# A change to a kernel

A Trainium2 kernel in Tile. Each change is traced through the code before it is run; then its result is given, and at the end why.

## The inputs

From the reference program:

~~~python
D_MODEL = 1024
BATCH = 1
SEQ = 1024
DEPTH = 1
HEAD_DIM = 64
DIL_PAIRS = ((128, 1), (512, 4), (2048, 16))
N_DIL_GROUPS = len(DIL_PAIRS)
HEADS_PER_DIL_GROUP = 4
N_DIL_HEADS = N_DIL_GROUPS * HEADS_PER_DIL_GROUP
DIL_WIDTH = N_DIL_HEADS * HEAD_DIM
DIL_OUT_WIDTH = HEADS_PER_DIL_GROUP * HEAD_DIM
N_FOX_HEADS = 8
FOX_WIDTH = N_FOX_HEADS * HEAD_DIM
FOX_BLOCK = 128
N_BRANCHES = 2
D_FF = -(-8 * D_MODEL // (3 * 256)) * 256
RMS_EPS = 1e-6
NEG_INF = -1e30
ATTN_SCALE = HEAD_DIM ** -0.5
IN_COLS = 3 * DIL_WIDTH + 3 * FOX_WIDTH + N_FOX_HEADS + N_BRANCHES * D_MODEL
kernel_name = 'hybrid_dilated_fox_gated_block'
_drawn_inputs = setup_inputs
def setup_inputs(seed: int = 0) -> dict:
    key = jax.random.key(seed)
    ks = jax.random.split(key, 13)
    f32 = jnp.float32
    def dense(k, shape, fan_in, gain=1.0):
        return jax.random.normal(k, shape, f32) * (gain * fan_in ** -0.5)
    return {
        'x': jax.random.normal(ks[0], (BATCH, SEQ, D_MODEL), f32),
        'norm_mix_g': 1.0 + 0.01 * jax.random.normal(ks[1], (DEPTH, D_MODEL), f32),
        'w_in': dense(ks[2], (DEPTH, D_MODEL, IN_COLS), D_MODEL),
        'b_fgt': jax.random.uniform(ks[3], (DEPTH, N_FOX_HEADS), f32, 1.0, 4.0),
        'b_gate': 0.01 * jax.random.normal(ks[4], (DEPTH, N_BRANCHES * D_MODEL), f32),
        'w_dil_out': dense(ks[5], (DEPTH, DIL_OUT_WIDTH, D_MODEL), DIL_OUT_WIDTH),
        'w_fox_out': dense(ks[6], (DEPTH, FOX_WIDTH, D_MODEL), FOX_WIDTH),
        'w_out': dense(ks[7], (DEPTH, D_MODEL, D_MODEL), D_MODEL),
        'norm_ffn_g': 1.0 + 0.01 * jax.random.normal(ks[8], (DEPTH, D_MODEL), f32),
        'w_ffn_in': dense(ks[9], (DEPTH, D_MODEL, 2 * D_FF), D_MODEL),
        'w_ffn_down': dense(ks[10], (DEPTH, D_FF, D_MODEL), D_FF),
        'norm_final_g': 1.0 + 0.01 * jax.random.normal(ks[11], (D_MODEL,), f32),
    }
def setup_inputs(seed=0):
    import zlib
    import numpy as np
    out = dict(_drawn_inputs(seed))
    spreads = {}
    factors = {'norm_mix_g': 8.0, 'b_gate': 30.178, 'norm_ffn_g': 34.111, 'norm_final_g': 31.996}
    for name, (base, spread) in spreads.items():
        noise = np.random.default_rng([zlib.crc32(name.encode()), seed]).standard_normal(out[name].shape)
        drawn = base * np.exp(spread * noise) if base else spread * noise
        out[name] = __import__('jax').numpy.asarray(drawn.astype(out[name].dtype))
    for name, factor in factors.items():
        out[name] = (out[name] * factor).astype(out[name].dtype)
    return out
~~~

## The kernel

This version passes the check below. Parts that the changes do not touch are left out, as marked.

~~~python
from contextlib import ExitStack
import concourse.bass as bass
import concourse.tile as tile
from concourse import bass_isa, mybir
from concourse.masks import make_identity
from concourse._compat import with_exitstack
F32 = mybir.dt.float32
F32R = mybir.dt.float32r
I32 = mybir.dt.int32
AF = mybir.ActivationFunctionType
ALU = mybir.AluOpType
PSUM = bass.MemoryType.PSUM
P = 128
D = 1024
S = 1024
KT = D // P
NT = S // P
HALF = 512
DH = 64
SCALE = DH ** -0.5
EPS = 1e-6
DIL_W = 768
FOX_W = 512
# ... lines 24 to 26 left out
DFF = 2816
NFF = DFF // P
NEG = -1e30
BIG = 1e33
SLOPES = [2.0 ** (-8.0 * k / 12.0) for k in range(1, 13)]
class Pair:
    def __init__(self, hi, lo):
        self.hi, self.lo = hi, lo
    def __getitem__(self, idx):
        return Pair(self.hi[idx], self.lo[idx])
@with_exitstack
def layer_kernel(
# ... lines 39 to 53 left out
):
# ... lines 55 to 57 left out
    def pool_of(name, bufs, side="left"):
        return tc.tile_pool(name=name, bufs=bufs, side=side, reuse_waits="tile")
    wpool = ctx.enter_context(tc.tile_pool(name="wpool", bufs=2))
    cpool = ctx.enter_context(tc.tile_pool(name="cpool", bufs=1))
    small = ctx.enter_context(tc.tile_pool(name="small", bufs=4))
    right = ctx.enter_context(tc.tile_pool(name="right", bufs=1, side="right")).tile([P, 88], F32, name="right")
    nc.gpsimd.memset(right[:], 0.0)
    h_ctx = pool_of("hpool", 1)
    hpool = h_ctx.__enter__()
    psd = ctx.enter_context(tc.tile_pool(name="psd", bufs=6, space=PSUM))
    psf = ctx.enter_context(tc.tile_pool(name="psf", bufs=2, space=PSUM))
    dpool = ctx.enter_context(tc.tile_pool(name="dpool", bufs=1, space=bass.MemoryType.DRAM))
    o_dram = dpool.tile([6, P, S], F32, name="o_dram")
    uid = [0]
    def nm(s):
        uid[0] += 1
        return f"{s}_{uid[0]}"
    def pd():
        return psd.tile([P, HALF], F32, tag="d", name=nm("pd"))
    def split(hi, lo, src):
        nc.scalar.activation(out=hi, in_=src, func=AF.Copy)
        nc.vector.tensor_tensor(out=lo, in0=src, in1=hi.bitcast(F32), op=ALU.subtract)
    def mm3(psum, w, m, start, stop):
        nc.tensor.matmul(psum, w.hi, m.hi, start=start, stop=False)
        nc.tensor.matmul(psum, w.hi, m.lo, start=False, stop=False)
        last_mm[0] = nc.tensor.matmul(psum, w.lo, m.hi, start=False, stop=stop)
    last_mm = [None]
    last_w = [None]
    def load_w(src, kt, n, tag="w", bufs=2, pool=None, chunk=None, rpool=None, rbufs=2, shared=0, between=None):
        pool = pool or wpool
        row = -(-n // P) * P
        hi = pool.tile([P, kt, row], F32R, tag=tag + "h", name=nm("wh"), bufs=bufs)
        lo = pool.tile([P, kt, row], F32R, tag=tag + "l", name=nm("wl"), bufs=bufs)
        chunk = chunk or n
        for c0 in range(0, n, chunk):
            cs = slice(c0, min(n, c0 + chunk))
            own = rpool and c0 >= shared
            raw = (rpool if own else wpool).tile([P, kt, cs.stop - c0], F32, tag="wr", name=nm("wr"),
                                                 bufs=rbufs if own else 2)
            last_w[0] = nc.sync.dma_start(out=raw[:], in_=src[:, cs].rearrange("(k p) c -> p k c", p=P))
            if between and c0 == chunk:
                between()
            split(hi[:, :, cs], lo[:, :, cs], raw[:])
        return Pair(hi, lo)
    nc.scalar.preload_act_table_set("natural_log_exp_and_others")
    ident = cpool.tile([P, P], F32, name="ident")
    make_identity(nc, ident[:])
    ones = cpool.tile([P, P], F32, name="ones")
    epst = cpool.tile([P, 1], F32, name="epst")
    nc.gpsimd.memset(epst[:], EPS)
    def load_gain(pool, g):
        t = pool.tile([P, D], F32, tag="gain", name=nm("gain"), bufs=1)
        nc.scalar.dma_start(out=t[:], in_=g.broadcast_to([P, D]))
        return t
    def rstd(ss, by_sqrt):
        def tiny(n):
            return small.tile([P, 1], F32, tag=n, name=nm(n))
        y, t, v, r = tiny("y"), tiny("t"), tiny("v"), tiny("r")
        nc.vector.tensor_scalar(out=v[:], in0=ss[:], scalar1=1.0 / D, scalar2=EPS,
                                op0=ALU.mult, op1=ALU.add)
        if by_sqrt:
            nc.scalar.activation(out=t[:], in_=ss[:], func=AF.Sqrt, scale=1.0 / D, bias=epst[:])
# ... lines 120 to 130 left out
    def norm_transpose(xt, gain, hT, col, pool, by_sqrt, bufs=2):
        hn = pool.tile([P, D], F32, tag="hn", name=nm("hn"), bufs=bufs)
        ss = small.tile([P, 1], F32, tag="ss", name=nm("ss"))
# ... lines 134 to 137 left out
        for k0 in range(0, KT, 4):
            pt = psf.tile([P, HALF], F32, tag="f", name=nm("pt"))
# ... lines 140 to 144 left out
    def projT1(w, h2, evac, hh):
        pt = pd()
        for k in range(KT):
            mm3(pt[:], w[:, k], h2[hh][:, k], k == 0, k == KT - 1)
        evac(hh, pt)
    def projT(w, h2, evac, kt=KT):
        pt = [pd(), pd()]
        for k in range(kt):
            for hh in range(2):
                m = h2[hh][:, k]
                nc.tensor.matmul(pt[hh][:], w.hi[:, k], m.hi, start=(k == 0), stop=False)
                nc.tensor.matmul(pt[hh][:], w.hi[:, k], m.lo, start=False, stop=False)
            for hh in range(2):
                m = h2[hh][:, k]
                nc.tensor.matmul(pt[hh][:], w.lo[:, k], m.hi, start=False, stop=(k == kt - 1))
        for hh in range(2):
            evac(hh, pt[hh])
    hT_t = hpool.tile([P, 2, KT, S], F32R, name="hT_t")
    hT_all = Pair(hT_t[:, 0], hT_t[:, 1])
    hT = [hT_all[:, :, hh * HALF:(hh + 1) * HALF] for hh in range(2)]
    g_dram = dpool.tile([2 * KT, P, S], F32, name="g_dram")
    fqk_dram = dpool.tile([2, 4, P, S], F32, name="fqk_dram")
    vf_dram = dpool.tile([NT, P, FOX_W], F32, name="vf_dram")
    dqk_dram = dpool.tile([2, 3, 2, P, S], F32, name="dqk_dram")
    vd_dram = dpool.tile([3, NT, P, 256], F32, name="vd_dram")
    STR = ((1, 4, 8), (1, 8, 8))
    def view(t, r):
        return t.rearrange("p (i r) -> p r i", r=r)
    def ahead(pool, c0, dst, dl=1, sc=1.0):
        pf = [psf.tile([P, HALF], F32, tag="f", name=nm("pf")) for _ in range(2)]
        w = load_w(w_in[:, c0:c0 + P], KT, P)
        for hh in range(2):
            for k in range(KT):
                mm3(pf[hh][:], w[:, k], hT[hh][:, k], k == 0, k == KT - 1)
        n = HALF // dl
        st = pool.tile([P, dl, S // dl], F32, tag="fst", name=nm("fst"), bufs=2)
        for hh in range(2):
            nc.scalar.activation(out=st[:, :, hh * n:(hh + 1) * n], in_=view(pf[hh][:], dl), func=AF.Copy, scale=sc)
        nc.scalar.dma_start(out=dst, in_=st[:].rearrange("p r i -> p (r i)"))
    def dil_cols(u, g, a):
        return a * DIL_W + g * 256 + u * P
    TWOS = [[(0, g, a) for g in range(2)] for a in range(2)]
    BESIDE = [(0, 2, 0), (0, 2, 1)] + [(1, g, a) for g in range(3) for a in range(2)]
    B11, B21 = hT[0][:, :4], hT[0][:, 4:]
    B12, B22 = hT[1][:, :4], hT[1][:, 4:]
    def raw_w(src):
        t = wpool.tile([P, KT, P], F32, tag="wr", name=nm("wr"), bufs=2)
        nc.sync.dma_start(out=t[:], in_=src.rearrange("(k p) c -> p k c", p=P))
        return t
    def pair_of(raw, k=KT, pool=None, tag="w", bufs=2):
        pool = pool or wpool
        w = Pair(pool.tile([P, k, P], F32R, tag=tag + "h", name=nm("wh"), bufs=bufs),
                 pool.tile([P, k, P], F32R, tag=tag + "l", name=nm("wl"), bufs=bufs))
        split(w.hi[:], w.lo[:], raw)
        return w
    def left_side(pool, rg, ru, bufs):
        g1, g2, u1, u2 = rg[:, :4], rg[:, 4:], ru[:, :4], ru[:, 4:]
        A1 = pair_of(rg[:])
        s12 = pool.tile([P, KT, P], F32, tag="s", name=nm("s12"), bufs=2)
        nc.gpsimd.tensor_tensor(out=s12[:, :4], in0=u1, in1=u2, op=ALU.add)
        nc.gpsimd.tensor_tensor(out=s12[:, 4:], in0=s12[:, :4], in1=g1, op=ALU.subtract)
        S12 = pair_of(s12[:], KT, pool, "s12", bufs)
        s34 = pool.tile([P, KT, P], F32, tag="s", name=nm("s34"), bufs=2)
        nc.gpsimd.tensor_tensor(out=s34[:, :4], in0=g1, in1=u1, op=ALU.subtract)
        nc.gpsimd.tensor_tensor(out=s34[:, 4:], in0=g2, in1=s12[:, 4:], op=ALU.subtract)
        S34 = pair_of(s34[:], KT, pool, "s34", 1)
        return A1, S12, S34, pair_of(u2, 4, pool, "a22", 2)
    def prod(bank, a, b, first=False):
        for k in range(4):
            w, m = a[:, k], b[:, k]
            for n, (p, q) in enumerate(((w.hi, m.hi), (w.hi, m.lo), (w.lo, m.hi))):
                last_mm[0] = nc.tensor.matmul(bank[:], p, q, start=first and k == 0 and n == 0,
                                              stop=k == 3 and n == 2, skip_group_check=True)
    def projections(pool, T, c, dst, dls, sc):
        T1, T2, T3, T4 = T
        A1, S12, S34, A22 = left_side(pool, *[raw_w(w_in[:, c0:c0 + P]) for c0 in c], 1)
        b1, b2, b3 = pd(), pd(), pd()
        o1, o2 = [pool.tile([P, dl, S // dl], F32, tag="qo", name=nm("qo"), bufs=3) for dl in dls]
        n1, n2 = [HALF // dl for dl in dls]
        cc, v2, v3 = [pool.tile([P, HALF], F32, tag=n, name=nm(n), bufs=1) for n in ("cc", "v2", "v3")]
        def copy(out, bank, r=1):
            nc.scalar.activation(out=out, in_=view(bank[:], r), func=AF.Copy, scale=sc)
        def join(out, bank, other, r=1):
            p, q = view(bank[:], r), view(other[:], r)
            if sc == 1.0:
                nc.vector.tensor_tensor(out=out, in0=p, in1=q, op=ALU.add)
            else:
                nc.vector.scalar_tensor_tensor(out=out, in0=p, scalar=sc, in1=q, op0=ALU.mult, op1=ALU.add)
        flat = view(cc[:], 1), view(v2[:], 1), view(v3[:], 1)
        prod(b1, A1[:, :4], B11, True)
        copy(flat[0], b1)
        prod(b2, S12[:, 4:], T2, True)
        join(flat[1], b2, cc)
        prod(b1, A1[:, 4:], B21)
        copy(o1[:, :, :n1], b1, dls[0])
        prod(b2, S34[:, :4], T3)
        join(flat[2], b2, cc)
        prod(b3, S12[:, :4], T1, True)
        join(o2[:, :, n2:], b3, v3, dls[1])
        prod(b2, A22, T4)
        join(o2[:, :, :n2], b2, cc, dls[1])
        prod(b3, S34[:, 4:], B22)
        join(o1[:, :, n1:], b3, v2, dls[0])
        for o, d in zip((o2, o1), dst[::-1]):
            nc.gpsimd.dma_start(out=d, in_=o[:].rearrange("p r i -> p (r i)"))
    LAG = 3
# ... lines 251 to 254 left out
    def finish(pool, po, den, o):
        dn = pool.tile([P, HALF], F32, tag="den", name=nm("den"), bufs=1)
        rn = pool.tile([P, HALF], F32, tag="rc", name=nm("rc"), bufs=1)
        nc.scalar.activation(out=rn[:], in_=den[:], func=AF.Ln)
        nc.scalar.activation(out=rn[:], in_=rn[:], func=AF.Exp, scale=-1.0)
        nc.vector.tensor_tensor(out=dn[:], in0=den[:], in1=rn[:], op=ALU.mult)
        nc.vector.scalar_tensor_tensor(out=dn[:], in0=dn[:], scalar=2.0, in1=rn[:],
                                       op0=ALU.subtract, op1=ALU.mult)
        nc.vector.scalar_tensor_tensor(out=o, in0=po[:], scalar=-1.0, in1=dn[:],
                                       op0=ALU.mult, op1=ALU.mult)
    def turns(ops):
        done = []
        for two in zip(*ops[::-1]):
            for o, a, b in two:
                def mm():
                    return nc.tensor.matmul(o, a, b, start=True, stop=True)
                if len(done) < 2:
                    done.append(mm())
                else:
                    with tc.issue_after(done[0].ins), tc.issue_after(done[1].ins):
                        mm()
    lf = cpool.tile([P, NT, 8], F32, name="lf")
    negc = cpool.tile([P, NT, 8], F32, name="negc")
    with pool_of("foxv", 2) as vpool:
        xts = []
        def load_x():
            i = len(xts)
            if i < NT:
                xts.append(vpool.tile([P, D], F32, tag="xt", name=nm("xt"), bufs=4))
                nc.sync.dma_start(out=xts[i][:], in_=x[i * P:(i + 1) * P, :])
# ... lines 285 to 287 left out
        bg = cpool.tile([P, 16], F32, name="bg")
        bf = cpool.tile([P, 8], F32, name="bf")
# ... lines 290 to 295 left out
        def values(i):
            hh, c = divmod(i * P, HALF)
            st = vpool.tile([P, FOX_W], F32, tag="vst", name=nm("vst"), bufs=2)
            n = 256 if i < 2 else FOX_W
            for c0 in range(0, FOX_W, n):
                pv = pd()
                for k in range(KT):
                    mm3(pv[:, :n], hT[hh][:, k, c:c + P], wv[:, k, c0:c0 + n], k == 0, k == KT - 1)
                nc.vector.tensor_copy(st[:, c0:c0 + n], pv[:, :n])
            nc.gpsimd.dma_start(out=vf_dram[i], in_=st[:])
# ... lines 306 to 312 left out
    with pool_of("comb1", 1) as tpool:
        hl = tpool.tile([P, 2, 4, 4, HALF], F32R, name="tT1")
        T1, T2, T3, T4 = T = [Pair(hl[:, 0, i], hl[:, 1, i]) for i in range(4)]
        def form(k0):
            ks = slice(k0, k0 + 2)
            f1, f2, f3, f4 = [wpool.tile([P, 2, HALF], F32, tag=t, name=nm("f"), bufs=2)
                              for t in ("wh", "wh", "wl", "wl")]
            def vec(out, p, q, op=ALU.subtract):
                nc.vector.tensor_tensor(out=out[:], in0=p[:], in1=q[:], op=op)
            def back(out, b):
                vec(out, b.hi[:, ks].bitcast(F32), b.lo[:, ks].bitcast(F32), ALU.add)
            def keep(t, f):
                split(t.hi[:, ks], t.lo[:, ks], f[:])
            back(f3, B11)
            back(f2, B12)
            back(f4, B22)
            vec(f1, f2, f3)
            keep(T1, f1)
            vec(f2, f4, f2)
            keep(T3, f2)
            vec(f4, f4, f1)
            keep(T2, f4)
            back(f3, B21)
            vec(f3, f3, f4)
            keep(T4, f3)
        with pool_of("dilv", 1) as vpool:
            w12 = Pair(*[vpool.tile([P, KT, 512], F32R, name=nm("wv"), bufs=1) for _ in range(2)])
            w0 = Pair(*[vpool.tile([P, KT, 264], F32R, name=nm("wv"), bufs=1) for _ in range(2)])
            for w, cols in ((w0, [(2 * DIL_W, 128, 0), (2 * DIL_W + 128, 128, 128), (FGT0, 8, 256)]),
                            (w12, [(2 * DIL_W + 256 + i * P, P, i * P) for i in range(4)])):
                for c0, n, at in cols:
                    raw = wpool.tile([P, KT, n], F32, tag="wr" if n == P else "wf", name=nm("wr"), bufs=2 if n == P else 1)
                    nc.sync.dma_start(out=raw[:], in_=w_in[:, c0:c0 + n].rearrange("(k p) c -> p k c", p=P))
                    split(w.hi[:, :, at:at + n], w.lo[:, :, at:at + n], raw[:])
            for g0, w, n in ((0, w0, 264), (1, w12, 512)):
                for tt in range(NT):
                    pv = pd()
                    for k in range(KT):
                        st = hT_all[:, k, tt * P:(tt + 1) * P] if g0 == 0 else hT_all[:, k, tt::8]
                        mm3(pv[:, :n], st, w[:, k, :n], k == 0, k == KT - 1)
                    st = vpool.tile([P, 512], F32, tag="vst", name=nm("vst"), bufs=2)
                    m = n // 256 * 256
                    nc.scalar.activation(out=st[:, :m], in_=pv[:, :m], func=AF.Copy)
                    if g0 == 0:
                        nc.vector.tensor_tensor(out=lf[:, tt, :], in0=pv[:, 256:264], in1=bf[:], op=ALU.add)
                        nc.scalar.dma_start(out=vd_dram[0, tt], in_=st[:, :m])
                    else:
                        nc.scalar.dma_start(out=vd_dram[1:3, tt].rearrange("g p c -> p g c"),
                                            in_=st[:].rearrange("p (g c) -> p g c", g=2))
            form(0)
            form(2)
        with pool_of("cums", 1) as cums:
            upper = cums.tile([P, P], F32, name="upper", bufs=1)
            nc.gpsimd.memset(upper[:], 1.0)
            nc.gpsimd.affine_select(out=upper[:], in_=upper[:], compare_op=ALU.is_ge, fill=0.0, base=0,
                                    pattern=[[1, P]], channel_multiplier=-1)
            az = cums.tile([P, NT * 8], F32, name="az", bufs=1)
            u = cums.tile([P, NT * 8], F32, name="u", bufs=1)
            t1 = cums.tile([P, NT * 8], F32, name="t1", bufs=1)
            z = lf[:].rearrange("p a b -> p (a b)")
            nc.vector.tensor_scalar(out=t1[:], in0=z, scalar1=-1.0, scalar2=None, op0=ALU.mult)
            nc.vector.tensor_tensor(out=az[:], in0=z, in1=t1[:], op=ALU.min)
            nc.scalar.activation(out=az[:], in_=az[:], func=AF.Exp)
            nc.vector.tensor_scalar(out=u[:], in0=az[:], scalar1=1.0, scalar2=None, op0=ALU.add)
            nc.vector.tensor_scalar(out=t1[:], in0=u[:], scalar1=-1.0, scalar2=None, op0=ALU.add)
            nc.vector.tensor_tensor(out=az[:], in0=az[:], in1=t1[:], op=ALU.subtract)
            nc.vector.reciprocal(out=t1[:], in_=u[:])
            nc.vector.tensor_tensor(out=az[:], in0=az[:], in1=t1[:], op=ALU.mult)
            nc.scalar.activation(out=u[:], in_=u[:], func=AF.Ln)
            nc.vector.tensor_tensor(out=az[:], in0=az[:], in1=u[:], op=ALU.add)
            nc.vector.scalar_tensor_tensor(out=z, in0=z, scalar=0.0, in1=az[:],
                                           op0=ALU.min, op1=ALU.subtract)
            pc = pd()
            nc.tensor.matmul(pc[:, 0:64], upper[:], z, start=True, stop=True)
            nc.tensor.matmul(pc[:, 64:128], ones[:], z, start=True, stop=True)
            tot = cums.tile([P, NT, 8], F32, name="tot", bufs=1)
            nc.vector.tensor_copy(tot[:], pc[:, 64:128].rearrange("p (a b) -> p a b", a=NT))
            for i in range(1, NT - 1):
                nc.vector.tensor_tensor(out=tot[:, i, :], in0=tot[:, i, :], in1=tot[:, i - 1, :], op=ALU.add)
            nc.vector.tensor_scalar(out=negc[:, 0, :], in0=pc[:, 0:8], scalar1=-1.0, scalar2=None,
                                    op0=ALU.mult)
            nc.vector.scalar_tensor_tensor(out=negc[:, 1:, :],
                                           in0=pc[:, 8:64].rearrange("p (a b) -> p a b", b=8), scalar=-1.0,
                                           in1=tot[:, 0:NT - 1, :], op0=ALU.mult, op1=ALU.subtract)
        with pool_of("proj", 1) as upool:
            for pr in range(0, 4, 2):
                for a in range(2):
                    c0 = FOX0 + a * FOX_W + pr * P
                    projections(upool, T, (c0, c0 + P), [fqk_dram[a, pr + i] for i in range(2)], (1, 1), 1.0)
            for two in TWOS:
                projections(upool, T, [dil_cols(*t) for t in two], [dqk_dram[t] for t in two],
                            [STR[a][g] for u, g, a in two], (SCALE, 1.0)[two[0][2]])
    f_ctx = pool_of("ahead", 1, side="right")
    fpool = f_ctx.__enter__()
    with pool_of("fox", 1) as spool:
        vf = spool.tile([P, NT, 4, 2, DH], F32, name="vf", bufs=1)
        nc.gpsimd.dma_start(out=vf[:].rearrange("p t a b d -> p t (a b d)"), in_=vf_dram.rearrange("t p c -> p t c"))
        def fox_qk(pool, ql, pr):
            qx = [pool.tile([P, S], F32R, tag=f"qx{e}", name=nm("qx"), bufs=1) for e in range(2)]
            kx = [pool.tile([P, S], F32R, tag=f"kx{e}", name=nm("kx"), bufs=1) for e in range(2)]
            for a, xs, sc in ((0, qx, SCALE), (1, kx, 1.0)):
                for e in range(2):
                    raw = pool.tile([P, S], F32, tag="qraw", name=nm("qraw"), bufs=2)
                    for at in half:
                        nc.sync.dma_start(out=raw[at, :], in_=fqk_dram[a, pr, half[e], :])
                    nc.scalar.activation(out=xs[e][:], in_=raw[:], func=AF.Copy, scale=sc)
                    rows = half[e] if a == 0 else half[1 - e]
                    hi = xs[e][rows, :].bitcast(F32)
                    if a == 0:
                        nc.vector.scalar_tensor_tensor(out=ql[e][rows, :], in0=raw[rows, :], scalar=sc, in1=hi,
                                                       op0=ALU.mult, op1=ALU.subtract)
                    else:
                        nc.vector.tensor_tensor(out=xs[e][rows, :], in0=raw[rows, :], in1=hi, op=ALU.subtract)
            return qx, ql, kx
        def fox_scores(pool, qk, h, b):
            qx, ql, kx = qk
            e = h % 2
            nj = 4 * b + 4
            width = [HALF - P * max(0, j - 4 * b) for j in range(nj)]
            off = [sum(width[:j]) for j in range(nj + 1)]
            L = pool.tile([P, off[nj]], F32, tag=f"L{b}", name=nm("L"), bufs=2)
            Mx = pool.tile([P, HALF], F32, tag="Mx", name=nm("Mx"), bufs=4)
            for j in range(nj):
# ... lines 436 to 438 left out
                kj = kx[e][:, j * P:(j + 1) * P]
                nc.tensor.matmul(pt[:, HALF - n:], kj, qx[e][:, qs], start=True, stop=False)
                nc.tensor.matmul(pt[:, HALF - n:], kj, ql[e][:, qs], start=False, stop=True)
                Lj = L[:, off[j]:off[j + 1]]
                c0 = HALF - width[j]
                nc.scalar.activation(out=Lj, in_=pt[:, c0:], func=AF.Identity,
                                     bias=negc[:, j, h:h + 1])
                if j >= 4 * b:
                    nc.gpsimd.affine_select(out=Lj[:, :P], in_=Lj[:, :P], compare_op=ALU.is_ge,
                                            fill=NEG, base=0, pattern=[[1, P]], channel_multiplier=-1)
                if j == 0:
                    if b == 0:
                        nc.vector.tensor_copy(Mx[:, :P], Lj[:, :P])
                else:
                    prev = L[:, c0:HALF] if j == 1 else Mx[:, c0:]
                    nc.vector.tensor_tensor(out=Mx[:, c0:], in0=prev, in1=Lj, op=ALU.max)
            nc.gpsimd.partition_all_reduce(Mx[:], Mx[:], P, bass_isa.ReduceOp.max)
            return L, Mx, width, off
        def fox_exp(sc, b):
# ... lines 458 to 460 left out
            for j0, j1 in runs:
# ... lines 462 to 464 left out
                if n == 1:
                    nc.vector.tensor_tensor(out=Lr, in0=Lr, in1=Mx[:, c0:], op=ALU.subtract)
                else:
                    L3 = Lr.rearrange("p (a c) -> p a c", a=n)
                    nc.vector.tensor_tensor(out=L3, in0=L3,
                                            in1=Mx[:].unsqueeze(1).broadcast_to([P, n, HALF]),
                                            op=ALU.subtract)
                nc.scalar.activation(out=Lr, in_=Lr, func=AF.Exp)
            for j in range(1, nj):
                c0 = HALF - width[j]
                if j == 1 and c0:
                    nc.vector.tensor_copy(Mx[:, :c0], L[:, :c0])
                prev = L[:, c0:HALF] if j == 1 else Mx[:, c0:]
                nc.vector.tensor_tensor(out=Mx[:, c0:], in0=prev, in1=L[:, off[j]:off[j + 1]], op=ALU.add)
        def fox_values(pool, scs, pr, b):
            nj = 4 * b + 4
            for sc in scs:
                fox_exp(sc, b)
            po, den = pd(), pd()
            for j in range(nj - 1, -1, -1):
                for e in (1, 0):
                    L, _, width, off = scs[e]
                    nc.tensor.matmul(po[half[e], HALF - width[j]:], vf[:, j, pr, e], L[:, off[j]:off[j + 1]],
                                     start=(j == nj - 1), stop=(j == 0), skip_group_check=True)
            for e in (1, 0):
                nc.tensor.matmul(den[half[e], :], ones[:, :64], scs[e][1][:], start=True, stop=True)
            o = pool.tile([P, HALF], F32, tag="o", name=nm("o"), bufs=2)
            finish(pool, po, den, o[:])
            nc.gpsimd.dma_start(out=o_dram[2 + pr, :, b * HALF:(b + 1) * HALF], in_=o[:])
        with pool_of("foxa", 2) as apool:
            pend = None
            ql = [apool.tile([P, S], F32R, name=f"ql{e}", bufs=1) for e in range(2)]
            for e in range(2):
                nc.gpsimd.memset(ql[e][half[1 - e], :].bitcast(F32), 0.0)
            for pr in range(4):
                qk = fox_qk(apool, ql, pr)
                for b in range(2):
                    unit = [fox_scores(apool, qk, 2 * pr + e, b) for e in range(2)], pr, b
                    if pend:
                        fox_values(apool, *pend)
                    pend = unit
            fox_values(apool, *pend)
    for u, g, a in BESIDE:
        ahead(fpool, dil_cols(u, g, a), dqk_dram[u, g, a], STR[a][g], (SCALE, 1.0)[a])
    with pool_of("dil", 1) as spool:
        R0 = spool.tile([P, 256], F32, name="R0", bufs=1)
        R1 = spool.tile([P, 2, 256], F32, name="R1", bufs=1)
        R2 = spool.tile([P, P], F32, name="R2", bufs=1)
        with pool_of("dilm", 1) as mpool:
            ri = mpool.tile([P, 256], I32, name="ri", bufs=1)
            nc.gpsimd.iota(out=ri[:], pattern=[[1, 256]], base=0, channel_multiplier=-1)
            nc.vector.tensor_copy(R0[:], ri[:])
            nc.vector.tensor_scalar(out=R2[:], in0=R0[:, :P], scalar1=8.0, scalar2=None, op0=ALU.mult)
            nc.gpsimd.affine_select(out=R0[:], in_=R0[:], compare_op=ALU.is_ge, fill=BIG, base=0,
                                    pattern=[[1, 256]], channel_multiplier=-1)
            nc.gpsimd.affine_select(out=R0[:], in_=R0[:], compare_op=ALU.is_ge, fill=BIG, base=P,
                                    pattern=[[-1, 256]], channel_multiplier=1)
            nc.gpsimd.affine_select(out=R2[:], in_=R2[:], compare_op=ALU.is_ge, fill=BIG, base=0,
                                    pattern=[[1, P]], channel_multiplier=-1)
            odd = mpool.tile([P, P], I32, name="odd", bufs=1)
            oddf = mpool.tile([P, P], F32, name="oddf", bufs=1)
            nc.vector.tensor_scalar(out=odd[:], in0=ri[:, :P], scalar1=1, scalar2=None, op0=ALU.bitwise_and)
            nc.vector.tensor_copy(oddf[:], odd[:])
            nc.vector.scalar_tensor_tensor(out=R2[:], in0=oddf[:], scalar=BIG, in1=R2[:],
                                           op0=ALU.mult, op1=ALU.add)
            r1 = mpool.tile([P, 2, 256], I32, name="r1", bufs=1)
            nc.gpsimd.iota(out=r1[:], pattern=[[-1, 2], [1, 256]], base=0, channel_multiplier=-2)
            nc.vector.tensor_copy(R1[:], r1[:])
            nc.gpsimd.affine_select(out=R1[:], in_=R1[:], compare_op=ALU.is_ge, fill=BIG, base=0,
                                    pattern=[[-1, 2], [1, 256]], channel_multiplier=-2)
            nc.gpsimd.affine_select(out=R1[:], in_=R1[:], compare_op=ALU.is_ge, fill=BIG, base=P,
                                    pattern=[[1, 2], [-1, 256]], channel_multiplier=2)
        vd = spool.tile([P, 3, NT, 2, 2, DH], F32, name="vd", bufs=1)
        for g in range(3):
            nc.gpsimd.dma_start(out=vd[:, g].rearrange("p t a b d -> p t (a b d)"),
                                in_=vd_dram[g].rearrange("t p c -> p t c"))
        def dil_qk(pool, u):
            qk = [[None, None] for _ in range(3)]
            for g in range(3):
                for a in range(2):
                    qk[g][a] = pool.tile([P, STR[a][g], S // STR[a][g]], F32, tag=f"qk{g}{a}", name=nm("dqk"), bufs=1)
                    nc.sync.dma_start(out=qk[g][a][:].rearrange("p r i -> p (r i)"), in_=dqk_dram[u, g, a])
            return qk
        def dil_scores(pool, qk, u, b):
            L0, L1, L2, Mx = [[pool.tile([P] + d, F32, tag=n, name=nm(n), bufs=bufs) for e in range(2)]
                              for n, d, bufs in (("L0", [NT, P], 3), ("L1", [2, 2, 256], 3),
                                                 ("L2", [4, P], 3), ("Mx", [HALF], 4))]
            def rows(g, a, e):
                return qk[g][a][half[e]]
            for jj in range(2):
                pts = [pd(), pd()]
                ms = [P if j < NT - 1 else 64 for j in range(4 * jj, 4 * jj + 4)]
                turns([[(pts[e][:, i * P:i * P + m], rows(0, 1, e)[:, 0, j * P:(j + 1) * P],
                         rows(0, 0, e)[:, 0, j * P + b:j * P + 2 * m:2])
                        for i, (j, m) in enumerate(zip(range(4 * jj, NT), ms))] for e in range(2)])
                for e in range(2):
                    for a, m, w in ((0, 4, P),) if jj == 0 else ((0, 3, P), (3, 1, 64)):
                        nc.vector.scalar_tensor_tensor(
                            out=L0[e][:, 4 * jj + a:4 * jj + a + m, :w], scalar=-SLOPES[2 * u + e],
                            in0=R0[:, b:2 * w:2].unsqueeze(1).broadcast_to([P, m, w]),
                            in1=pts[e][:, a * P:a * P + m * w].rearrange("p (a c) -> p a c", a=m),
                            op0=ALU.mult, op1=ALU.add)
            pts = [pd(), pd()]
            turns([[(pts[e][:, i * P:(i + 1) * P], rows(2, 1, e)[:, b + 2 * i], rows(2, 0, e)[:, b + 2 * i])
                    for i in range(4)] for e in range(2)])
            for e in range(2):
                nc.vector.scalar_tensor_tensor(
                    out=L2[e][:], in0=R2[:].unsqueeze(1).broadcast_to([P, 4, P]), scalar=-SLOPES[8 + 2 * u + e],
                    in1=pts[e][:].rearrange("p (a c) -> p a c", a=4), op0=ALU.mult, op1=ALU.add)
            for r2 in range(2):
                r = b + 2 * r2
                pts = [pd(), pd()]
                turns([[(pts[e][:, kb * 256:kb * 256 + 256], rows(1, 1, e)[:, r + 4 * kb], rows(1, 0, e)[:, r])
                        for kb in range(2)] for e in range(2)])
                for e in range(2):
                    nc.vector.scalar_tensor_tensor(
                        out=L1[e][:, r2], in0=R1[:], scalar=-4.0 * SLOPES[4 + 2 * u + e],
                        in1=pts[e][:].rearrange("p (k i) -> p k i", k=2), op0=ALU.mult, op1=ALU.add)
            scs = list(zip(L0, L1, L2, Mx))
            for sc in scs:
                over_keys(sc, ALU.max)
                nc.gpsimd.partition_all_reduce(sc[3][:], sc[3][:], P, bass_isa.ReduceOp.max)
            return scs
        def by_query(Mx):
            return (Mx[:].rearrange("p (a c) -> p a c", a=NT), Mx[:].rearrange("p (i r) -> p r i", r=2),
                    Mx[:].rearrange("p (m c) -> p c m", c=4))
        def over_keys(sc, op):
            L0, L1, L2, Mx = sc
            M0, M1, M2 = by_query(Mx)
            nc.vector.tensor_copy(M0[:, 0], L0[:, 0, :64])
            nc.vector.tensor_tensor(out=M0[:, 1:], in0=L0[:, 1:, :64], in1=L0[:, :NT - 1, 64:], op=op)
            nc.vector.tensor_tensor(out=M2, in0=M2, in1=L2[:], op=op)
            for kb in range(2):
                nc.vector.tensor_tensor(out=M1, in0=M1, in1=L1[:, :, kb], op=op)
        def dil_exp(sc):
            L0, L1, L2, Mx = sc
            M0, M1, M2 = by_query(Mx)
            nc.vector.tensor_tensor(out=L0[:, :, :64], in0=L0[:, :, :64], in1=M0, op=ALU.subtract)
            nc.vector.tensor_tensor(out=L0[:, :NT - 1, 64:], in0=L0[:, :NT - 1, 64:], in1=M0[:, 1:],
                                    op=ALU.subtract)
            nc.scalar.activation(out=L0[:, :NT - 1], in_=L0[:, :NT - 1], func=AF.Exp)
            nc.scalar.activation(out=L0[:, NT - 1, :64], in_=L0[:, NT - 1, :64], func=AF.Exp)
            nc.vector.tensor_tensor(out=L2[:], in0=L2[:], in1=M2, op=ALU.subtract)
            nc.scalar.activation(out=L2[:], in_=L2[:], func=AF.Exp)
            for kb in range(2):
                nc.vector.tensor_tensor(out=L1[:, :, kb], in0=L1[:, :, kb], in1=M1, op=ALU.subtract)
            nc.scalar.activation(out=L1[:], in_=L1[:], func=AF.Exp)
            over_keys(sc, ALU.add)
        def dil_values(pool, scs, u, b, o):
            for sc in scs:
                dil_exp(sc)
            po, den = pd(), pd()
            todo = []
            for e in (1, 0):
                L0, L1, L2, _ = scs[e]
                p0, p1, p2 = po[half[e], :], *[po[half[e], :].rearrange(*v, **n) for *v, n in (
                    ("p (i r) -> p r i", dict(r=2)), ("p (m c) -> p c m", dict(c=4)))]
                one = [(p1[:, r2], 1, b + 2 * r2 + 4 * kb, L1[:, r2, kb]) for r2 in range(2) for kb in range(2)]
                one += [(p2[:, c2], 2, b + 2 * c2, L2[:, c2]) for c2 in range(4)]
                for j in range(NT):
                    m = P if j < NT - 1 else 64
                    one.append((p0[:, j * 64:j * 64 + m], 0, j, L0[:, j, :m]))
                todo.append(one)
            n = len(todo[0])
            for i in range(n):
                for e, one in zip((1, 0), todo):
                    dst, g, tt, src = one[i]
                    nc.tensor.matmul(dst, vd[:, g, tt, u, e], src, start=(i == 0), stop=(i == n - 1),
                                     skip_group_check=True)
            for e in (1, 0):
                nc.tensor.matmul(den[half[e], :], ones[:, :64], scs[e][3][:], start=True, stop=True)
            finish(pool, po, den, o[:, b::2])
            if b == 1:
                nc.gpsimd.dma_start(out=o_dram[u], in_=o[:])
        with pool_of("dila", 1) as apool:
            pend = None
            for u in range(2):
                qk = dil_qk(apool, u)
                o = apool.tile([P, S], F32, tag="o", name=nm("o"), bufs=1)
                for b in range(2):
                    unit = dil_scores(apool, qk, u, b), u, b, o
                    if pend:
                        dil_values(apool, *pend)
                    pend = unit
            dil_values(apool, *pend)
    for br, dt in merge_order:
        n = br * KT + dt
        ahead(fpool, GATE0 + n * P, g_dram[n])
    f_ctx.__exit__(None, None, None)
    with pool_of("gates", 2) as mpool:
        def land():
            return mpool.tile([P, S], F32, tag="land", name=nm("land"), bufs=4)
        ohl = {}
        def load_o(br, c0, n):
            o = Pair(mpool.tile([P, n, S], F32R, name=nm("oh"), bufs=1),
                     mpool.tile([P, n, S], F32R, name=nm("ol"), bufs=1))
            for c in range(n):
                raw = land()
                nc.gpsimd.dma_start(out=raw[:], in_=o_dram[c0 + c])
                split(o.hi[:, c], o.lo[:, c], raw[:])
            ohl[br] = o
        def merge(br, dt):
# ... lines 667 to 670 left out
            if br == 1:
                ms[dt] = mpool.tile([P, S], F32, tag="m", name=nm("m"), bufs=LAG + 2)
            def evac(hh, pt):
                hs = slice(hh * HALF, (hh + 1) * HALF)
                m, g = ms[dt][:, hs], gt[:, hs]
                if br == 1:
                    nc.vector.tensor_tensor(out=m, in0=pt[:], in1=g, op=ALU.mult)
                else:
                    nc.vector.tensor_tensor(out=g, in0=pt[:], in1=g, op=ALU.mult)
                    nc.vector.tensor_tensor(out=m, in0=m, in1=g, op=ALU.add)
                    split(hT[hh].hi[:, dt], hT[hh].lo[:, dt], m)
            wsrc, kt = ((w_dil_out, 2), (w_fox_out, 4))[br]
            w = load_w(wsrc[:, dt * P:(dt + 1) * P], kt, P)
# ... lines 684 to 690 left out
    x1_dram = dpool.tile([NT, P, D], F32, name="x1_dram")
    x_ctx = pool_of("xpool", 1, side="right")
    x1 = x_ctx.__enter__().tile([P, NT, D], F32, name="x1")
# ... lines 694 to 699 left out
                def mms(t, k):
                    mm3(pts[t][:], hT[hh][:, k, t * P:(t + 1) * P], ws[k // 2][:, k % 2], k == 0, k == KT - 1)
                def take(t):
                    xs = x1[:, 4 * hh + t, c0:c0 + HALF]
                    nc.vector.tensor_tensor(out=xs, in0=pts[t][:], in1=xs, op=ALU.add)
                    if c0 > 0:
                        nc.scalar.dma_start(out=x1_dram[4 * hh + t], in_=x1[:, 4 * hh + t, :])
                        norm_transpose(x1[:, 4 * hh + t, :], gain2, hT[hh], t * P, mpool, True, 4)
# ... lines 708 to 727 left out
    a_dram = dpool.tile([NFF, P, S], F32, name="a_dram")
    t_ctx = pool_of("comb", 1)
    tT = t_ctx.__enter__().tile([P, 2, 3, 4, HALF], F32R, name="tT")
    T2, T3, T4 = [Pair(tT[:, 0, i], tT[:, 1, i]) for i in range(3)]
    T1 = B12
    def from_bank(out, bank, other, op=ALU.add):
        nc.vector.tensor_tensor(out=out, in0=bank[:], in1=other[:], op=op)
    PLAIN = 2
    k_ctx = pool_of("keep", 1, side="right")
    f1 = k_ctx.__enter__().tile([P, 4, HALF], F32, name="f1")
    with pool_of("first", 2) as fpool:
        def plain(j):
            sg = [fpool.tile([P, HALF], F32, tag="sg", name=nm("sg")) for _ in range(2)]
            a = fpool.tile([P, S], F32, tag="a", name=nm("a"))
            def evac_g(hh, pt):
                nc.scalar.activation(out=sg[hh][:], in_=pt[:], func=AF.Sigmoid)
                nc.vector.tensor_tensor(out=sg[hh][:], in0=pt[:], in1=sg[hh][:], op=ALU.mult)
            def evac_u(hh, pt):
                nc.vector.tensor_tensor(out=a[:, hh * HALF:(hh + 1) * HALF], in0=pt[:], in1=sg[hh][:],
                                        op=ALU.mult)
# ... lines 748 to 756 left out
        f2, f3, f4 = [fpool.tile([P, 4, HALF], F32, name=nm("f"), bufs=1) for _ in range(3)]
        def vec(out, p, q, op=ALU.subtract):
            nc.vector.tensor_tensor(out=out[:], in0=p[:], in1=q[:], op=op)
        def back(out, b):
            vec(out, b.hi.bitcast(F32), b.lo.bitcast(F32), ALU.add)
# ... lines 762 to 776 left out
    with pool_of("up", 1) as fpool:
        def tmp(n):
            return fpool.tile([P, HALF], F32, tag=n, name=nm(n), bufs=1)
        def up(j):
            A1, S12, S34, A22 = left_side(fpool, *[raw_w(w_ffn_in[:, c:c + P]) for c in (j * P, DFF + j * P)], 2)
            b1, b2, b3 = pd(), pd(), pd()
            a = fpool.tile([P, S], F32, tag="a", name=nm("a"), bufs=2)
# ... lines 784 to 810 left out
    groups, at = [], 0
# ... lines 812 to 814 left out
    with pool_of("down", 1) as fpool:
        acc = fpool.tile([P, NT, D], F32, name="acc", bufs=1)
        for gi, grp in enumerate(groups):
# ... lines 818 to 826 left out
            for t in range(NT):
                sq = [None, None]
                if last:
                    xf = fpool.tile([P, D], F32, tag="xf", name=nm("xf"), bufs=3)
                if gi == 3:
                    xr = fpool.tile([P, D], F32, tag="xf", name=nm("xr"), bufs=3)
                    nc.gpsimd.dma_start(out=xr[:], in_=x1_dram[t])
                for ch in range(2):
# ... lines 835 to 843 left out
                    if last:
                        sq[ch] = small.tile([P, 1], F32, tag="sq", name=nm("sq"))
# ... lines 846 to 849 left out
                if last:
                    ss = small.tile([P, 1], F32, tag="ss", name=nm("ss"))
# ... lines 852 to 862 left out
_INS = ['x', 'norm_mix_g', 'w_in', 'b_fgt', 'b_gate', 'w_dil_out', 'w_fox_out', 'w_out',
        'norm_ffn_g', 'w_ffn_in', 'w_ffn_down', 'norm_final_g']
_OUTS = [((1, 1024, 1024), 'float32')]
def kernel(**inputs):
# ... lines 867 to 873 left out
    for name in _INS:
        a = _np.ascontiguousarray(inputs[name])
        arrays[f"in_{name}_dram"] = a
        args.append(nc.dram_tensor(f"in_{name}_dram", a.shape, _mybir.dt.from_np(a.dtype), kind="ExternalInput").ap())
    for i, (shape, dtype) in enumerate(_OUTS):
        dt = _mybir.dt.from_np(_np.dtype(dtype))
        args.append(nc.dram_tensor(f"out_{i}_dram", shape, dt, kind="ExternalOutput").ap())
# ... lines 881 to 886 left out
~~~

## The check

Each version is built for the chip and then run in the instruction-level simulator with its race detector on. The run must end, and the outputs must be finite and agree with the reference within bounds. A version can fail by a data race, a semaphore race, a deadlock, NaN or inf, wrong values, a read of memory that it has not written, or a refusal by the build. The simulator fills memory that was never written with NaN and refuses most reads of bytes that still belong to an earlier tile. Tile gives a tile its slot at its first write; tiles of one tag take their slots in the order in which the code first writes them, while other ready work may be reordered; a deadlock over slots is found when the kernel is built.

## Change 1, to the kernel above

~~~diff
--- before.py
+++ after.py
@@ -76,7 +76,7 @@
         return psd.tile([P, HALF], F32, tag="d", name=nm("pd"))
     def split(hi, lo, src):
         nc.scalar.activation(out=hi, in_=src, func=AF.Copy)
-        nc.vector.tensor_tensor(out=lo, in0=src, in1=hi.bitcast(F32), op=ALU.subtract)
+        return nc.vector.tensor_tensor(out=lo, in0=src, in1=hi.bitcast(F32), op=ALU.subtract)
     def mm3(psum, w, m, start, stop):
         nc.tensor.matmul(psum, w.hi, m.hi, start=start, stop=False)
         nc.tensor.matmul(psum, w.hi, m.lo, start=False, stop=False)
@@ -343,7 +343,7 @@
                 for c0, n, at in cols:
                     raw = wpool.tile([P, KT, n], F32, tag="wr" if n == P else "wf", name=nm("wr"), bufs=2 if n == P else 1)
                     nc.sync.dma_start(out=raw[:], in_=w_in[:, c0:c0 + n].rearrange("(k p) c -> p k c", p=P))
-                    split(w.hi[:, :, at:at + n], w.lo[:, :, at:at + n], raw[:])
+                    last = split(w.hi[:, :, at:at + n], w.lo[:, :, at:at + n], raw[:])
             for g0, w, n in ((0, w0, 264), (1, w12, 512)):
                 for tt in range(NT):
                     pv = pd()
@@ -359,9 +359,10 @@
                     else:
                         nc.scalar.dma_start(out=vd_dram[1:3, tt].rearrange("g p c -> p g c"),
                                             in_=st[:].rearrange("p (g c) -> p g c", g=2))
-            form(0)
-            form(2)
-        with pool_of("cums", 1) as cums:
+            with tc.issue_after(last.ins):
+                form(0)
+                form(2)
+        def decay(cums):
             upper = cums.tile([P, P], F32, name="upper", bufs=1)
             nc.gpsimd.memset(upper[:], 1.0)
             nc.gpsimd.affine_select(out=upper[:], in_=upper[:], compare_op=ALU.is_ge, fill=0.0, base=0,
@@ -399,11 +400,40 @@
                 for a in range(2):
                     c0 = FOX0 + a * FOX_W + pr * P
                     projections(upool, T, (c0, c0 + P), [fqk_dram[a, pr + i] for i in range(2)], (1, 1), 1.0)
+                if pr == 0:
+                    decay(upool)
             for two in TWOS:
                 projections(upool, T, [dil_cols(*t) for t in two], [dqk_dram[t] for t in two],
                             [STR[a][g] for u, g, a in two], (SCALE, 1.0)[two[0][2]])
-    f_ctx = pool_of("ahead", 1, side="right")
+    f_ctx = pool_of("beside", 1)
     fpool = f_ctx.__enter__()
+    R0 = fpool.tile([P, 256], F32, name="R0", bufs=1)
+    R1 = fpool.tile([P, 2, 256], F32, name="R1", bufs=1)
+    R2 = fpool.tile([P, P], F32, name="R2", bufs=1)
+    with pool_of("dilm", 1) as mpool:
+        ri = mpool.tile([P, 256], I32, name="ri", bufs=1)
+        nc.gpsimd.iota(out=ri[:], pattern=[[1, 256]], base=0, channel_multiplier=-1)
+        nc.vector.tensor_copy(R0[:], ri[:])
+        nc.vector.tensor_scalar(out=R2[:], in0=R0[:, :P], scalar1=8.0, scalar2=None, op0=ALU.mult)
+        nc.gpsimd.affine_select(out=R0[:], in_=R0[:], compare_op=ALU.is_ge, fill=BIG, base=0,
+                                pattern=[[1, 256]], channel_multiplier=-1)
+        nc.gpsimd.affine_select(out=R0[:], in_=R0[:], compare_op=ALU.is_ge, fill=BIG, base=P,
+                                pattern=[[-1, 256]], channel_multiplier=1)
+        nc.gpsimd.affine_select(out=R2[:], in_=R2[:], compare_op=ALU.is_ge, fill=BIG, base=0,
+                                pattern=[[1, P]], channel_multiplier=-1)
+        odd = mpool.tile([P, P], I32, name="odd", bufs=1)
+        oddf = mpool.tile([P, P], F32, name="oddf", bufs=1)
+        nc.vector.tensor_scalar(out=odd[:], in0=ri[:, :P], scalar1=1, scalar2=None, op0=ALU.bitwise_and)
+        nc.vector.tensor_copy(oddf[:], odd[:])
+        nc.vector.scalar_tensor_tensor(out=R2[:], in0=oddf[:], scalar=BIG, in1=R2[:],
+                                       op0=ALU.mult, op1=ALU.add)
+        r1 = mpool.tile([P, 2, 256], I32, name="r1", bufs=1)
+        nc.gpsimd.iota(out=r1[:], pattern=[[-1, 2], [1, 256]], base=0, channel_multiplier=-2)
+        nc.vector.tensor_copy(R1[:], r1[:])
+        nc.gpsimd.affine_select(out=R1[:], in_=R1[:], compare_op=ALU.is_ge, fill=BIG, base=0,
+                                pattern=[[-1, 2], [1, 256]], channel_multiplier=-2)
+        nc.gpsimd.affine_select(out=R1[:], in_=R1[:], compare_op=ALU.is_ge, fill=BIG, base=P,
+                                pattern=[[1, 2], [-1, 256]], channel_multiplier=2)
     with pool_of("fox", 1) as spool:
         vf = spool.tile([P, NT, 4, 2, DH], F32, name="vf", bufs=1)
         nc.gpsimd.dma_start(out=vf[:].rearrange("p t a b d -> p t (a b d)"), in_=vf_dram.rearrange("t p c -> p t c"))
@@ -507,37 +537,13 @@
     for u, g, a in BESIDE:
         ahead(fpool, dil_cols(u, g, a), dqk_dram[u, g, a], STR[a][g], (SCALE, 1.0)[a])
     with pool_of("dil", 1) as spool:
-        R0 = spool.tile([P, 256], F32, name="R0", bufs=1)
-        R1 = spool.tile([P, 2, 256], F32, name="R1", bufs=1)
-        R2 = spool.tile([P, P], F32, name="R2", bufs=1)
-        with pool_of("dilm", 1) as mpool:
-            ri = mpool.tile([P, 256], I32, name="ri", bufs=1)
-            nc.gpsimd.iota(out=ri[:], pattern=[[1, 256]], base=0, channel_multiplier=-1)
-            nc.vector.tensor_copy(R0[:], ri[:])
-            nc.vector.tensor_scalar(out=R2[:], in0=R0[:, :P], scalar1=8.0, scalar2=None, op0=ALU.mult)
-            nc.gpsimd.affine_select(out=R0[:], in_=R0[:], compare_op=ALU.is_ge, fill=BIG, base=0,
-                                    pattern=[[1, 256]], channel_multiplier=-1)
-            nc.gpsimd.affine_select(out=R0[:], in_=R0[:], compare_op=ALU.is_ge, fill=BIG, base=P,
-                                    pattern=[[-1, 256]], channel_multiplier=1)
-            nc.gpsimd.affine_select(out=R2[:], in_=R2[:], compare_op=ALU.is_ge, fill=BIG, base=0,
-                                    pattern=[[1, P]], channel_multiplier=-1)
-            odd = mpool.tile([P, P], I32, name="odd", bufs=1)
-            oddf = mpool.tile([P, P], F32, name="oddf", bufs=1)
-            nc.vector.tensor_scalar(out=odd[:], in0=ri[:, :P], scalar1=1, scalar2=None, op0=ALU.bitwise_and)
-            nc.vector.tensor_copy(oddf[:], odd[:])
-            nc.vector.scalar_tensor_tensor(out=R2[:], in0=oddf[:], scalar=BIG, in1=R2[:],
-                                           op0=ALU.mult, op1=ALU.add)
-            r1 = mpool.tile([P, 2, 256], I32, name="r1", bufs=1)
-            nc.gpsimd.iota(out=r1[:], pattern=[[-1, 2], [1, 256]], base=0, channel_multiplier=-2)
-            nc.vector.tensor_copy(R1[:], r1[:])
-            nc.gpsimd.affine_select(out=R1[:], in_=R1[:], compare_op=ALU.is_ge, fill=BIG, base=0,
-                                    pattern=[[-1, 2], [1, 256]], channel_multiplier=-2)
-            nc.gpsimd.affine_select(out=R1[:], in_=R1[:], compare_op=ALU.is_ge, fill=BIG, base=P,
-                                    pattern=[[1, 2], [-1, 256]], channel_multiplier=2)
-        vd = spool.tile([P, 3, NT, 2, 2, DH], F32, name="vd", bufs=1)
-        for g in range(3):
-            nc.gpsimd.dma_start(out=vd[:, g].rearrange("p t a b d -> p t (a b d)"),
+        vd = [None, None, None]
+        def load_vd(pool, g):
+            vd[g] = pool.tile([P, NT, 2, 2, DH], F32, tag=f"vd{g}", name=nm("vd"), bufs=1)
+            nc.gpsimd.dma_start(out=vd[g][:].rearrange("p t a b d -> p t (a b d)"),
                                 in_=vd_dram[g].rearrange("t p c -> p t c"))
+        load_vd(spool, 0)
+        load_vd(spool, 1)
         def dil_qk(pool, u):
             qk = [[None, None] for _ in range(3)]
             for g in range(3):
@@ -546,9 +552,9 @@
                     nc.sync.dma_start(out=qk[g][a][:].rearrange("p r i -> p (r i)"), in_=dqk_dram[u, g, a])
             return qk
         def dil_scores(pool, qk, u, b):
-            L0, L1, L2, Mx = [[pool.tile([P] + d, F32, tag=n, name=nm(n), bufs=bufs) for e in range(2)]
-                              for n, d, bufs in (("L0", [NT, P], 3), ("L1", [2, 2, 256], 3),
-                                                 ("L2", [4, P], 3), ("Mx", [HALF], 4))]
+            L0, L2, Mx, L1 = [[pool.tile([P] + d, F32, tag=n, name=nm(n), bufs=bufs) for e in range(2)]
+                              for n, d, bufs in (("L0", [NT, P], 3), ("L2", [4, P], 3),
+                                                 ("Mx", [HALF], 4), ("L1", [2, 2, 256], 3))]
             def rows(g, a, e):
                 return qk[g][a][half[e]]
             for jj in range(2):
@@ -629,7 +635,7 @@
             for i in range(n):
                 for e, one in zip((1, 0), todo):
                     dst, g, tt, src = one[i]
-                    nc.tensor.matmul(dst, vd[:, g, tt, u, e], src, start=(i == 0), stop=(i == n - 1),
+                    nc.tensor.matmul(dst, vd[g][:, tt, u, e], src, start=(i == 0), stop=(i == n - 1),
                                      skip_group_check=True)
             for e in (1, 0):
                 nc.tensor.matmul(den[half[e], :], ones[:, :64], scs[e][3][:], start=True, stop=True)
@@ -640,9 +646,13 @@
             pend = None
             for u in range(2):
                 qk = dil_qk(apool, u)
-                o = apool.tile([P, S], F32, tag="o", name=nm("o"), bufs=1)
                 for b in range(2):
-                    unit = dil_scores(apool, qk, u, b), u, b, o
+                    scs = dil_scores(apool, qk, u, b)
+                    if b == 0:
+                        o = apool.tile([P, S], F32, tag="o", name=nm("o"), bufs=1)
+                    if not pend:
+                        load_vd(apool, 2)
+                    unit = scs, u, b, o
                     if pend:
                         dil_values(apool, *pend)
                     pend = unit
~~~

### Trace

1. The hunks in order.
 - `split` now returns its VectorE instruction.
 - In `dilv`, `last = split(...)`, and `form(0)`, `form(2)` run under `tc.issue_after(last.ins)` (tags "wh", "wl").
 - The `cums` pool becomes `def decay(cums)`, called as `decay(upool)` after the `pr == 0` projections (`upper`, `az`, `u`, `t1`, `tot`, one `pd()` bank).
 - `f_ctx` becomes the left pool "beside"; R0, R1, R2 and `dilm` are built there before `fox`.
 - `vd` becomes three tiles; 0 and 1 go in `spool`, 2 in `apool`.
 - The list order in `dil_scores` changes, the matmul reads `vd[g][:, tt, u, e]`, and `o` is made after the first scores.

2. `last`. The loops end at `w12`, i = 3, so `last` holds the VectorE subtract of that split. `issue_after` adds edges on that engine only, so the `vec` and `keep` subtracts of `form` follow it; ScalarE copies get no edge. Could `last` need `form`? It needs its DMA, a "wr" slot (2) and the `w12.hi` copy. The six raw P-wide tiles free slots through earlier splits. `form` takes "wh"/"wl", which those loads do not use. There is no cycle. The later flag in `down` that reads `if last:` was already there; its assignment lies in left-out lines 818 to 826, and the edge is taken long before.

3. `decay` names and data. `z` is `lf`, written for every `tt` by `in0=pv[:, 256:264]` with g0 == 0, before the call. `negc` is written in `decay` and first read as a bias in `fox_scores`, after `proj` closes. `ones` was read by the same matmul before; its filling is in left-out lines. `u` and `t1` are locals, so T1 and other names are untouched. The `upool` tags are s, s12h/l, s34h/l, a22h/l, qo, cc, v2, v3; none collides with upper, az, u, t1, tot, each made once.

4. `decay` and PSUM. Projections (pr 0, a 0) takes b1, b2, b3, a 1 takes three more, then `pc` is the seventh "d" tile of this run on 6 slots. It needs an earlier bank to be released by `join`s, none of which wait for `decay`. The next three banks follow `pc` in order; `pc` needs only the lf chain. The two start=True matmuls write columns 0:64 and 64:128. The Trainium skill's PSUM page says a first matmul clears bits over the bank, not data, so the first result stays, since nothing accumulates onto it. Exp and Ln lie in the preloaded set. Closed.

5. Space in `proj`, in bytes. hT_t 65536 and T 65536 make 131072. wpool: wh, wl, wr at 2 x 4096 each, 24576, plus wf 256, 24832. proj: s 8192, s12 8192, s34 8192, a22 8192, qo 12288, cc/v2/v3 6144, 51200. cpool 512 + 512 + 32 + 256 + 256 + 64 + 32 = 1664. small about 768, right 352. Sum 209888. New: 512 + 4 x 256 = 1536, giving 211424. The Trainium skill's SBUF page leaves about 208 KiB. It fits by about 1,400 on the printed tiles; any unprinted tile in cpool, small or wpool would eat into that.

6. Space in `fox`. hT 65536, wpool 24832, fixed 2784, beside: fst 8192 + R0 1024 + R1 2048 + R2 512 = 11776. vf 16384. foxa: qx/kx 16384, qraw 8192, L0 2 x 5120, L1 2 x 13312, Mx 8192, den/rc 4096, o 4096, ql 8192, 86016. Total 207328, about 5,500 below the limit. In `dil`: 93152 + 11776 + vd 16384 + dila (qk 24576, L0 12288, L1 12288, L2 6144, Mx 8192, o 4096, vd2 8192, den/rc 4096 = 79872) = 201184.

7. Pool nesting. "beside" opens after `comb1` closes, above hpool on the left. `dilm`, `fox` and `dil` open and close above it, and `f_ctx.__exit__` comes before "gates". LIFO holds. Does the first `fst` tile call, made after `fox` opened and closed, upset the layout? wpool likewise receives "wf" tiles after hpool was opened over it, and tile addresses are symbolic until scheduling. The slots stay reserved.

8. R tiles. The moved lines are the same; R0 is full before R2's `in0=R0[:, :P]`, and `ri` is read by `odd` before `dilm` closes. Their memory was T's, and the first writes wait on that tile under `reuse_waits="tile"`. `dilm` space passes to vf likewise. Could the GpSimd `iota` sit on its queue ahead of work the projections need? Its code comes after every projection, and its slot is free only once T's last reader is done, so the GpSimd `tensor_tensor` sums that the projections need are ahead of it. R0's last reads are in `dil_scores`, before the exit.

9. `vd`. The shape [P, NT, 2, 2, DH] is 1024 x ... = 8192 bytes; `vd[g][:, tt, u, e]` is [P, 64] as before. Trips: (u 0, b 0) has `pend` None, so `load_vd(apool, 2)` runs once; (0, 1) has `pend` set and first calls `dil_values`, reading all three. On (1, 0) and (1, 1) no load follows. `vd[2]` is filled before the first read.

10. `o` and the scores. At (1, 0) the new `o` is made before `dil_values` of (0, 1), but `pend` carries the old one. The new one's first write is in `dil_values` of (1, 0), after the old one's DMA at b == 1 in code order, so the one slot changes hands without a cycle. The unpacking L0, L2, Mx, L1 matches its list L0, L2, Mx, L1; slots go by first writes, whose order is unchanged: L0, L2, L1, Mx. With 3 slots, the second unit's e = 1 waits for the first unit's values, which wait for nothing in the second unit.

11. Weighing. No fault appeared. The riskiest new accesses are the decay tiles in `proj`, where the space margin is thin, and the late read of `vd[2]`, closed by `if not pend: load_vd(apool, 2)`. The forecast is a pass; the remaining doubt is mostly a refusal over space, then a slot deadlock.

Verdict before the run: it passes the check (chance of passing: 86 in 100).

### Result

The version passed the check.

## Why change 1 passed

A near version deadlocked:

~~~text
DeadlockException: Deadlock detected!
Tile vd_3777 (needed by I-3778, InstDMACopy from kernel.py::543) is waiting for a slot of tag 'vd' (without tag= or offset=, a tile's tag is its name) of pool 'dil' (bufs=1); all of that tag's slots are held by vd_3775.
Tile L0_552_3872 (needed by I-3890, InstTensorScalarPtr from kernel.py::568) is waiting for a slot of tag 'L0' of pool 'dila' (bufs=3); all of that tag's slots are held by L0_532_3794, L0_533_3795, L0_551_3871.
Tile L2_554_3874 (needed by I-3916, InstTensorScalarPtr from kernel.py::577) is waiting for a slot of tag 'L2' of pool 'dila' (bufs=3); all of that tag's slots are held by L2_534_3796, L2_535_3797, L2_553_3873.
[cut]
~~~

From that version to this one:

~~~diff
--- before.py
+++ after.py
@@ -360,5 +360,5 @@
                         nc.scalar.dma_start(out=vd_dram[1:3, tt].rearrange("g p c -> p g c"),
                                             in_=st[:].rearrange("p (g c) -> p g c", g=2))
-            if True:
+            with tc.issue_after(last.ins):
                 form(0)
                 form(2)
@@ -540,5 +540,5 @@
         vd = [None, None, None]
         def load_vd(pool, g):
-            vd[g] = pool.tile([P, NT, 2, 2, DH], F32, name="vd", bufs=1)
+            vd[g] = pool.tile([P, NT, 2, 2, DH], F32, tag=f"vd{g}", name=nm("vd"), bufs=1)
             nc.gpsimd.dma_start(out=vd[g][:].rearrange("p t a b d -> p t (a b d)"),
                                 in_=vd_dram[g].rearrange("t p c -> p t c"))
~~~

The change splits one `vd` tile into three. Two of them, `load_vd(spool, 0)` and `load_vd(spool, 1)`, are now made in one pool with `bufs=1`, and that is where the change could break most easily. What keeps it right is `tag=f"vd{g}"`: `vd0` and `vd1` are different tags, so each has its own slot and both tiles stay live.

The near version wrote `name="vd"` with no tag. The message states the rule: without tag= or offset=, a tile's tag is its name. Both tiles then shared the one slot of tag `vd` in pool `dil`, and the message shows vd_3777 waiting while vd_3775 holds it. These are likely groups 1 and 0.

Group 0 is read by `vd[g][:, tt, u, e]` in `dil_values` of every unit, so its slot is not released until the last unit. Each unit's values also read group 1, starting with `p1`, so the first unit cannot finish. Its L0 and L2 tiles keep their slots, and the second unit's `e = 1` tiles wait, as the lines for L0_552_3872 and L2_554_3874 show.

`vd[2]` lies in pool `dila`, apart from both. The kernel before the change had a single `vd` tile covering all three groups, so no slot was contested.

On a chip. No chip run of this version is shown, and a pass in the simulator leaves that open.

The trace in hindsight. The forecast was right. Step 10 holds a false claim, and step 4 a loose one: the last reader of `b1` is a `copy`, not a `join`. The space sums come out again at 211424, 207328 and 201184 bytes. Step 10 decided most, but its "wait for nothing in the second unit" is false: `po` and `den` are tiles of tag "d" that the code first writes after the second unit's ten score banks. Those score matmuls and the `e = 0` reads of them must run first. Up to five `e = 1` banks may then still be held, which leaves one of the six for `po`, and the matmuls into `po` let go of the first unit's L tiles, so there is still no cycle. Step 9 followed the shape and the load of `vd[2]`, but never set the tags of groups 0 and 1 against `bufs=1`, so the line that matters most went untested. The pass settles the doubts over space in `proj` and over a slot deadlock. The fillings of `ones` and `small` rested partly on left-out lines.

To carry over. When one tile is split into several made by a helper in the same pool with `bufs=1`, check that each has its own tag or name; if they share one, ask whether a consumer needs two of them at once.
